# A change to a kernel

A Trainium2 kernel in raw Bass. Each change is traced through the code before it is run; then its result is given, and at the end why.

## The inputs

From the reference program:

~~~python
D_MODEL = 1024
BATCH = 1
SEQ = 256
DEPTH = 2
DEC_BATCH = 8
DEC_SEQ = 4
PAST_LEN = 2048
PAGE_SIZE = 128
N_A_LAYERS = (DEPTH + 1) // 2
N_B_LAYERS = DEPTH // 2
N_VRES = max(N_B_LAYERS - 1, 0)
CHUNK = 128
A_WIDTH = 2 * D_MODEL
A_GROUPS = 8
A_GROUP_DIM = A_WIDTH // A_GROUPS
HEAD_DIM = 64
N_HEADS = D_MODEL // HEAD_DIM
LORA_W = 64
LORA_A = 64
LORA_V = 32
LORA_G = 160
D_FF = 2816
N_EXPERTS = 8
TOP_K = 2
RMS_EPS = 1e-6
LN_EPS = 1e-5
GN_EPS = 64e-5
kernel_name = "gmlp_chunk_rwkv7_hybrid_step"
~~~

The reference program's inputs, by name, type and shape:

~~~text
x_prompt: float32 [1, 256, 1024]
x_sample: float32 [8, 4, 1024]
state_shift: float32 [1, 8, 1024]
state_wkv: float32 [1, 8, 16, 64, 64]
norm_mix_g: float32 [2, 1024]
norm_ffn_g: float32 [2, 1024]
norm_out_g: float32 [1024]
a_w_in: float32 [1, 1024, 4096]
a_b_in: float32 [1, 4096]
a_ln_g: float32 [1, 2048]
a_ln_b: float32 [1, 2048]
a_w_s: float32 [1, 8, 128, 128]
a_b_s: float32 [1, 8, 128]
a_w_out: float32 [1, 2048, 1024]
b_mu: float32 [1, 6, 1024]
b_w_rkv: float32 [1, 3, 1024, 1024]
b_w0: float32 [1, 1024]
b_w1: float32 [1, 1024, 64]
b_w2: float32 [1, 64, 1024]
b_a0: float32 [1, 1024]
b_a1: float32 [1, 1024, 64]
b_a2: float32 [1, 64, 1024]
b_v0: float32 [0, 1024]
b_v1: float32 [0, 1024, 32]
b_v2: float32 [0, 32, 1024]
b_g1: float32 [1, 1024, 160]
b_g2: float32 [1, 160, 1024]
b_k_k: float32 [1, 1024]
b_k_a: float32 [1, 1024]
b_r_k: float32 [1, 16, 64]
b_lnx_g: float32 [1, 1024]
b_lnx_b: float32 [1, 1024]
b_w_out: float32 [1, 1024, 1024]
f_w_gate: float32 [1, 1024, 2816]
f_w_up: float32 [1, 1024, 2816]
f_w_down: float32 [1, 2816, 1024]
m_router: float32 [1, 1024, 8]
m_w_gate: float32 [1, 8, 1024, 2816]
m_w_up: float32 [1, 8, 1024, 2816]
m_w_down: float32 [1, 8, 2816, 1024]
~~~

## The kernel

This version passes the check below. Parts that the changes do not touch are left out, as marked.

~~~python
from contextlib import ExitStack
import concourse.bass as bass
from concourse import mybir
ALU = mybir.AluOpType
ACT = mybir.ActivationFunctionType
AX_X = mybir.AxisListType.X
F32 = mybir.dt.float32
F32R = mybir.dt.float32r
I32 = mybir.dt.int32
U32 = mybir.dt.uint32
P = 128
D, DC = 1024, 8
NP_, NB, NS = 256, 8, 4
SMP = NB * NS
T = NP_ + SMP
TILES = ((0, 128), (128, 128), (256, 32))
AW, AC = 2048, 16
G = 8
FF, FC = 2816, 22
# ... lines 20 to 26 left out
SLOT = 2048
RING = 4
MRING = 8
ARENA = 49328
# ... lines 31 to 34 left out
def trunk_kernel(nc, a, out):
    with ExitStack() as ctx:
        def sb(name, shape, dt=F32):
            return ctx.enter_context(nc.sbuf_tensor(name, shape, dt))
        def sem(name):
            return ctx.enter_context(nc.semaphore(name))
        banks = [ctx.enter_context(nc.psum_tensor(f"bank{i}", [P, 512], F32)) for i in range(8)]
# ... lines 42 to 51 left out
        with nc.sbuf_tensor("arena", [P, ARENA], F32) as arena:
            pass
        with ExitStack() as ff:
            def sbf(name, shape, dt=F32R):
                return ff.enter_context(nc.sbuf_tensor(name, shape, dt))
            fring = sbf("fring", [P, RING, SLOT], F32)
            fhH, fhL = sbf("fhH", [P, FC, T]), sbf("fhL", [P, FC, T])
            sbf("skip_g", [P, 3456], F32)
            fxH, fxL = sbf("fxH", [P, DC, T]), sbf("fxL", [P, DC, T])
            fw = [(sbf(f"fwH{i}", [P, SLOT]), sbf(f"fwL{i}", [P, SLOT])) for i in range(FRING)]
            sgF = sbf("sgF", [P, 4, T], F32)
            hfF = sbf("hfF", [P, 4, T], F32)
        with ExitStack() as first:
            def sba(name, shape, dt=F32R):
                return first.enter_context(nc.sbuf_tensor(name, shape, dt))
            lowW = [sba(f"lowW{i}", [P, SLOT]) for i in range(RING)]
            inH, inL = sba("inH", [P, DC, T]), sba("inL", [P, DC, T])
            inW01 = [sba(f"inW{i}", [P, 1024]) for i in range(2)]
            onesR = sba("onesR", [P, P])
            sba("skip_a", [P, 128], F32)
            vH, vL = sba("vH", [P, AC, T]), sba("vL", [P, AC, T])
            bsH, bsL = sba("bsH", [P, G, T]), sba("bsL", [P, G, T])
            sba("skip_b", [P, 19200], F32)
            inW2 = sba("inW2", [P, 1024])
        with ExitStack() as second:
            def sbb(name, shape, dt=F32R):
                return second.enter_context(nc.sbuf_tensor(name, shape, dt))
            sbb("skip_c", [P, RING * SLOT], F32)
            outW0 = sbb("outW0", [P, SLOT])
            sbb("skip_d", [P, 256], F32)
# ... lines 82 to 87 stand in the diff
        ering = sb("ering", [P, MRING, SLOT])
        wH = sb("wH", [P, HRING, SLOT], F32R)
        wL = sb("wL", [P, HRING, SLOT], F32R)
        with nc.sbuf_tensor("hrow", [P, 4, D], F32) as hrow:
            hrow = hrow[:, 1:4, :]
        hH, hL = [sb(name, [P, FC, CAP], F32R) for name in ("hH", "hL")]
        with nc.sbuf_tensor("ytk", [P, 3, 2, D], F32) as ytk:
            pass
        rows2 = sb("xrow", [P, 2, D])
        xrow = rows2[0:CAP]
        xgH, xgL = [sb(name, [P, DC, 2 * CAP], F32R) for name in ("xgH", "xgL")]
        ytk_rest = sb("ytk_rest", [P, 4 * D - 4 * DC * CAP])
        emem = sb("emem", [P, 1024])
        xtk = sb("xtk", [P, 3, D])
        yS = sb("yS", [P, D])
# ... lines 103 to 108 left out
        def view(off, n, pattern=None, parts=P, mem=None, **kw):
            v = (arena if mem is None else mem)[0:parts, off:off + n]
            return v.rearrange(pattern, **kw) if pattern else v
        def tokens(off, chunks=DC):
            return view(off, chunks * T, "p (c t) -> p c t", c=chunks)
        def slot(i, pattern, parts=P, n=SLOT, off=0, **kw):
            return view(i * SLOT + off, n, pattern, parts=parts, **kw)
        B = [RING * SLOT + DC * T * k for k in range(10)]
        TOK = B[9] + DC * T
        CHN = TOK + 9 * D
# ... lines 119 to 128 left out
        hT = tokens(B[0])
        uT = tokens(B[3], AC)
        vT = tokens(B[5], AC)
        inW = [x.rearrange("p (k n) -> p k n", k=DC) for x in (*inW01, inW2)]
        outW = [x.rearrange("p (k n) -> p k n", k=AC) for x in (outW1, outW0, outW2)]
        lnG = view(B[7], AW)
        lnB = view(B[7] + AW, AW)
        bsB = tokens(B[9])
        vtok = view(TOK, 3 * AW, "p (i n) -> p i n", i=3)
        xtok = view(TOK + 3 * AW, 3 * D, "p (i n) -> p i n", i=3)
        wsT = view(CHN, G * P, "p (g t) -> p g t", g=G)
        wsraw = view(CHN + G * P, G * P, "p (g t) -> p g t", g=G)
        wsS = view(CHN + 2 * G * P, G * SMP, "p (g t) -> p g t", g=G)
        lnst = view(CHN + 2 * G * P + G * SMP, 3 * 4 * 6, "p (i q s) -> p i q s", i=3, q=4)
        lnmv = view(CHN + 2 * G * P + G * SMP + 72, 6, "p (i s) -> p i s", i=3)
        lnrs = view(CHN + 2 * G * P + G * SMP + 78, 6, "p (i s) -> p i s", i=3)
        xstat = view(CHN + 2 * G * P + G * SMP + 84, 9, "p (k i) -> p k i", k=3)
        xnrow = view(TOK, 3 * D, "p (i n) -> p i n", i=3)
        xsq = view(TOK + 3 * D, 3 * D, "p (i n) -> p i n", i=3)
        xxT, m0T, m1T = tokens(B[1]), tokens(B[2]), tokens(B[3])
# ... lines 149 to 155 stand in the diff
        t1T = tokens(B[0])
        rkT = tokens(B[2])
        bonT = tokens(B[3])
        yT = tokens(B[7])
        ysq = view(CHN + 1024, 4 * T, "p (c t) -> p c t", c=4)
        rstd = tokens(B[0])
        KtT, BtT = tokens(B[0]), tokens(B[9])
        tok = view(TOK, 9 * D, "p (m i n) -> p m i n", m=3, i=3)
        Vk, Kk, Bk = tok[:, 0], tok[:, 1], tok[:, 2]
        MS = view(0, RING * SLOT, "p (s i h t) -> p s i h t", s=4, i=2, h=H)
        KL, BL, KA, BA = range(4)
        XT = view(B[0], 2 * D, "p (i h t) -> p i h t", i=2, h=H)
        X = view(B[0] + 2048, D, "p (h t) -> p h t", h=H)
        T1 = view(B[0] + 3072, D, "p (f h t) -> p f h t", f=2, h=8)
        St = view(CHN, 2 * 512, "p (b c i) -> p b c i", b=2, c=DC)
# ... lines 171 to 188 left out
        nat = [view(o, 512, "p (b j) -> p b j", b=NB) for o in
               (B[9], B[9] + 512, B[9] + 1024, B[9] + 1536, CHN + 7680, CHN + 8192, B[0] + 5888, B[0] + 6400)]
        S0 = [view(o + 512 * q, 512, "p (b i) -> p b i", b=NB) for o in (B[6], B[0] + 2304) for q in range(4)]
        KBx = view(B[8], 2048, "p (k x b j) -> p k x b j", parts=2 * SMP, k=2, x=2, b=NB)
# ... lines 193 to 195 left out
        XTq, Xq, T1q = [view(B[0] + 4352 + 512 * k, 512, "p (h t) -> p h t", parts=2 * SMP, h=H) for k in range(3)]
        SB = slice(SMP, 2 * SMP)
        wkvo = view(CHN + 1024 + 4 * T, 512, "p (c j) -> p c j", c=DC)
        h3T = tokens(B[8])
        def eview(off, n, pattern=None, parts=P, **kw):
            return view(off, n, pattern, parts=parts, mem=emem, **kw)
# ... lines 202 to 225 left out
        S = {}
        for name in """const pool_order vec_in x_in wsS_in vec_ready tr_ready xt_ready sq_ready
            norm_sum rms_ready rinv_ready h_ready f_hi f_lo f_xh f_xl bias_lo sq_sum gr_ready ws_tr ws_copied ws_masked z_ready gelu_done
            v_tr v_evac v_aggr std_ready v_rstd v_norm mix_ready mix_done ao_ready ffg_ready ffu_ready
            sg_ready hf_ready fd_ready masks end_tr end_rows shift_out xx_ready mx_ready
            lo1_ready lo1_done lo2_ready lo2_done kvr_ready kvr_done kk_raw kk_sq kn_ready kn_root kk_chain
# ... lines 232 to 239 left out
        landed = [sem(f"landed{i}") for i in range(MRING)]
        W_LO, X_HI, X_LO = 40, AC, DC + AC
        pieces = []
        def piece(loads, sem_name, value):
            pieces.append((loads, sem_name, value))
        w_in = a["a_w_in"][0].rearrange("(k p) n -> p k n", p=P)
        for n in range(16):
            q = (n + 8) % 16
            piece([(lambda s: slot(s, "p (k n) -> p k n", k=DC), w_in[:, :, 256 * q:256 * q + 256])],
                  "z_ready", 2 * n + 2)
        w_ao = a["a_w_out"][0].rearrange("(k p) n -> p k n", p=P)
        for c in range(DC):
            piece([(lambda s: slot(s, "p (k n) -> p k n", k=AC), w_ao[:, :, P * c:P * c + P])],
# ... lines 253 to 255 left out
        for q in range(11):
            for w, name in ((w_g, "ffg_ready"), (w_u, "ffu_ready")):
                piece([(lambda s: fring[:, s, :].rearrange("p (k n) -> p k n", k=DC), w[:, :, 256 * q:256 * q + 256])],
                      "f_lo", W_LO + 2 * q + (name == "ffu_ready") + 1)
        w_d = a["f_w_down"][0].rearrange("(k p) n -> p k n", p=P)
        for c in range(DC):
            for hf in range(2):
                piece([(lambda s: fring[:, s, 0:11 * P].rearrange("p (k n) -> p k n", k=11),
                        w_d[:, 11 * hf:11 * hf + 11, P * c:P * c + P])], "f_lo", W_LO + 22 + 2 * c + hf + 1)
        piece([(lambda s: slot(s, "p (k n) -> p k n", n=DC * P, k=DC)[:, :, 0:LW], a["b_w1"][0].rearrange("(k p) n -> p k n", p=P)),
               (lambda s: slot(s, "p (k n) -> p k n", n=DC * P, k=DC)[:, :, LW:P], a["b_a1"][0].rearrange("(k p) n -> p k n", p=P))],
              "lo1_ready", 1)
        piece([(lambda s: slot(s, "p (k n) -> p k n", n=DC * LG, k=DC), a["b_g1"][0].rearrange("(k p) n -> p k n", p=P))],
              "lo1_ready", 2)
        piece([(lambda s: slot(s, None, parts=LW, n=D), a["b_w2"][0]),
               (lambda s: slot(s, None, n=D, off=D)[LW:P], a["b_a2"][0])], "lo2_ready", 16)
        for m, i in enumerate((1, 2, 0)):
            w = a["b_w_rkv"][0, i].rearrange("(k p) n -> p k n", p=P)
            for q in range(4):
                piece([(lambda s: slot(s, "p (k n) -> p k n", k=DC), w[:, :, 256 * q:256 * q + 256])],
                      "kvr_ready", 8 * m + 2 * q + 2)
        piece([(lambda s: slot(s, None, n=D), a["b_g2"][0, 0:P]),
               (lambda s: slot(s, None, parts=LG - P, n=D, off=D), a["b_g2"][0, P:LG])], "g_ready", DC)
        w = a["b_w_out"][0].rearrange("(k p) n -> p k n", p=P)
        for q in range(4):
            piece([(lambda s: slot(s, "p (k n) -> p k n", k=DC), w[:, :, 256 * q:256 * q + 256])],
                  "wo_ready", 2 * q + 2)
        sums, arrival = [0] * RING, []
        for n, (loads, _, _) in enumerate(pieces):
            sums[n % RING] += 16 * len(loads)
            arrival.append(sums[n % RING])
        dense = sums + [0] * (MRING - RING)
        F_GU, FPIECES = 24, 38
        def f_words(n):
            return SLOT if n < 22 else 11 * P
# ... lines 291 to 383 left out
        def expert_load(sp, rd, g):
# ... lines 385 to 398 left out
            sp.dma_start(dst, src).then_inc(landed[g % MRING], 16)
# ... lines 400 to 411 left out
        def bc(ap, axis, shape):
            return ap.unsqueeze(axis).to_broadcast(shape)
        block = ctx.enter_context(nc.Block())
        @block.sync
        def _(sp):
            sp.dma_start(xtok[:, 0, :], a["x_prompt"][0, 0:128, :]).then_inc(S["x_in"], 16)
            sp.dma_start(xtok[:, 1, :], a["x_prompt"][0, 128:256, :]).then_inc(S["x_in"], 16)
            sp.dma_start(xtok[0:SMP, 2, :], a["x_sample"].rearrange("b t d -> (b t) d")).then_inc(S["x_in"], 16)
            def stream(lo, hi):
                for n in range(lo, hi):
                    if n >= RING:
                        _, name, value = pieces[n - RING]
                        sp.wait_ge(S[name], value)
                    for dst, src in pieces[n][0]:
                        sp.dma_start(dst(n % RING), src).then_inc(landed[n % RING], 16)
            stream(0, 24)
            sp.wait_ge(S["v_norm"], 3)
            sp.dma_start(out["chunk_v"].rearrange("a b t n -> (a b t) n"), vtok[0:SMP, 2, :]).then_inc(S["chunkv_out"], 16)
            stream(24, 65)
            sp.wait_ge(S["end_rows"], 2)
            sp.dma_start(out["shift_prompt"].rearrange("a b d -> (a b) d"), shrow[0:1, :]).then_inc(S["shift_out"], 16)
            sp.dma_start(out["shift_sample"].rearrange("a b d -> (a b) d"), shrow[1:1 + NB, :]).then_inc(S["shift_out"], 16)
            stream(65, len(pieces) - 5)
            sp.wait_ge(S["tk_act"], 18)
            sp.wait_ge(S["rb_ready"], DC)
            for p in range(DC):
                sp.dma_start(nat[p], a["state_wkv"][0, :, 2 * p:2 * p + 2].rearrange("b h i j -> (h i) b j")) \
                    .then_inc(S["nat_in"], 16)
            for st in steps:
                if st == ("xl", 1, 5):
                    sp.wait_ge(S["t1_ready"], 20)
                    stream(len(pieces) - 5, len(pieces) - 4)
                if st == ("y", 3):
                    sp.wait_ge(S["y_ready"], 4)
                    stream(len(pieces) - 4, len(pieces) - 1)
                if st[0] == "q_st":
                    p = st[1]
                    q_wait(sp, "q_so", p)
                    sp.dma_start(out["wkv_sample"][0, :, 2 * p:2 * p + 2].rearrange("b h i j -> (h i) b j"), nat[p]) \
                        .then_inc(S["q_out"], 16)
            sp.wait_ge(S["end_rows"], 3)
            sp.dma_start(out["wkv_prompt"][0, 0].rearrange("(c h) i j -> (h i) c j", h=2), wkvo).then_inc(S["st_out"], 16)
            stream(len(pieces) - 1, len(pieces))
# ... lines 455 to 496 left out
        def _(pool):
# ... lines 498 to 552 left out
            step(g.tensor_tensor(id64, ident[:, 0:64], ident[:, 64:128], ALU.add))
            bm = bmask[0:SMP]
            step(g.memset(bm, 1.0))
            step(g.affine_select(out=bm, in_=bm, compare_op=ALU.is_ge, fill=0.0, base=0,
                                 pattern=[[-NS, NB]], channel_multiplier=1))
            step(g.affine_select(out=bm, in_=bm, compare_op=ALU.is_ge, fill=0.0, base=NS - 1,
                                 pattern=[[NS, NB]], channel_multiplier=-1))
            step(g.tensor_copy(bmask[SB], bm))
            step(g.memset(segm, 1.0))
            step(g.memset(segm[:, 0:NP_].rearrange("p (n s) -> p n s", s=CH)[:, :, 0:1], 0.0))
            g.memset(segm[:, NP_:T].rearrange("p (n s) -> p n s", s=NS)[:, :, 0:1], 0.0).then_inc(S["masks"], 1)
            norm_add(1, tokens(B[2]))
            norm_add(2, tokens(B[7]))
            pool.wait_ge(landed[WA % RING], arrival[WA])
            mu_wa = vec[:, col["b_mu"] + 24:col["b_mu"] + 40].rearrange("p (i k) -> p k i", i=2)
# ... lines 568 to 573 stand in the diff
            pool.wait_ge(S["rb_ready"], DC)
            g.tensor_copy(XT, bc(id64, 1, [P, 2 * H, 64]).rearrange("p (i h) t -> p i h t", i=2)).then_inc(S["masks"], 1)
            pool.wait_ge(S["masks"], 3)
            g.tensor_copy(XTq[SB], bc(id64[SB, SMP:2 * SMP], 1, [SMP, H, SMP])).then_inc(S["masks"], 1)
            def key_blocks(p):
                kk = Kk[0:2 * SMP, 2, P * p:P * p + P].rearrange("p (x j) -> p x j", x=2)
                g.tensor_tensor(KBx[:, p % 2], bc(kk, 2, [2 * SMP, 2, NB, HD]),
                                bc(bmask.unsqueeze(1), 3, [2 * SMP, 2, NB, HD]), ALU.mult).then_inc(S["q_pool"], 1)
                q_wait(pool, "q_kb", p)
            pool.wait_ge(S["masks"], 4)
            pool.wait_ge(S["bon_ready"], DC)
            for c in range(DC):
                g.tensor_scalar(bonT[:, c, :], bonT[:, c, :], vcol("b_lnx_b", c), None, ALU.add).then_inc(S["gn_add"], 1)
            pool.wait_ge(S["gn_add"], DC)
            pool.wait_ge(S["sc_ready"], 16)
# ... lines 589 to 625 left out
            norm_add(3, tokens(B[9]))
# ... lines 627 to 661 left out
        def _(act):
# ... lines 663 to 679 left out
            def a_raw(n):
                return slot((n // 2) % RING, "p (k n) -> p k n", k=DC)[:, :, P * (n % 2):P * (n % 2) + P]
            def a_w_high(n):
                if n % 2 == 0:
                    act.wait_ge(landed[(n // 2) % RING], arrival[n // 2])
                if n >= 3:
                    act.wait_ge(S["z_ready"], n - 2)
                nc.scalar.activation(inW[n % 3], a_raw(n), ACT.Copy).then_inc(S["f_hi"], 1)
            def o_w_high(c):
                act.wait_ge(landed[c % RING], arrival[16 + c])
# ... lines 690 to 695 left out
                nc.scalar.activation(outW[c % 3], slot(c % RING, "p (k n) -> p k n", k=AC), ACT.Copy) \
                    .then_inc(S["f_hi"], 1)
            nc.scalar.activation(onesR[:, :], ones[:, :], ACT.Copy)
            a_w_high(0)
            a_w_high(1)
            for c in range(DC):
                act.wait_ge(S["tr_ready"], c + 2)
                nc.scalar.activation(inH[:, c, :], banks[c][:, 0:T], ACT.Copy, scale=vcol("norm_mix_g", c)) \
# ... lines 704 to 709 left out
            for g_ in range(32):
# ... lines 711 to 713 left out
                if g_ == 28:
                    act.wait_ge(S["v_norm"], 3)
                    nc.scalar.activation(bsH[:, :, :], bsB, ACT.Copy).then_inc(S["std_ready"], 1)
# ... lines 717 to 727 left out
            def f_w_high(n):
                act.wait_ge(landed[(F_GU + n) % RING], arrival[F_GU + n])
# ... lines 730 to 737 left out
                nc.scalar.activation(fw[n % FRING][0][:, 0:w], fring[:, (F_GU + n) % RING, 0:w], ACT.Copy) \
                    .then_inc(S["f_hi"], 1)
            o_w_high(1)
            for c in range(AC):
# ... lines 742 to 744 left out
                nc.scalar.activation(vH[:, c, :], vP[:, c, :], ACT.Copy).then_inc(S["f_xh"], 1)
            for c in range(DC):
# ... lines 747 to 749 left out
                nc.scalar.activation(fxH[:, c, :], xT[:, c, :], ACT.Copy, scale=vcol("norm_ffn_g", c)) \
                    .then_inc(S["f_xh"], 1)
                norm_square(1, tokens(B[2]), c)
                if c == 5 or c == 6:
                    f_w_high(c - 5)
            for n in range(FPIECES):
                if n + 2 < FPIECES:
                    f_w_high(n + 2)
                if n == 26:
                    nc.scalar.activation(vecrows[:, 0, 0:1], eps[:, 0:1], ACT.Sqrt)
                if n == 0:
                    norm_root(1)
                if n and n % 2 == 0 and n <= 22:
                    for j in range(2):
                        m = n - 2 + j
                        act.wait_ge(S["hf_ready"], m + 1)
                        nc.scalar.activation(fhH[:, m, :], hfF[:, m % 4, :], ACT.Copy).then_inc(S["f_xh"], 1)
                if n % 2 == 1 and n < 22:
                    for j in range(2):
                        m = n - 1 + j
                        act.wait_ge(S["gr_ready"], m + 1)
# ... lines 771 to 776 stand in the diff
                    .then_inc(S["end_rows"], 1)
            act.wait_ge(S["masks"], 1)
# ... lines 779 to 784 stand in the diff
            for n in range(16):
                act.wait_ge(S["lo2_ready"], n + 1)
# ... lines 787 to 796 stand in the diff
                        s_.activation(kkT[:, c, :], QR[:, c, 0, :], ACT.Square).then_inc(S["kk_sq"], 1)
                if n == 12:
                    act.wait_ge(S["kn_root"], DC)
                    s_.activation(kkT, kkT, ACT.Ln).then_inc(S["kn_root"], 1)
                    act.wait_ge(S["kn_root"], DC + 1)
                    s_.activation(kkT, kkT, ACT.Exp, scale=-0.5).then_inc(S["kn_root"], 1)
            act.wait_ge(S["scan_ready"], DC + 1)
            s_.activation(dT, dT, ACT.Exp, scale=-DECAY).then_inc(S["exp_ready"], 1)
            act.wait_ge(S["kk_chain"], DC + 2)
            s_.activation(kkT, t1T, ACT.Exp, scale=-DECAY).then_inc(S["exp_ready"], 1)
            act.wait_ge(S["exp_ready"], 2)
            s_.activation(t1T, t1T, ACT.Exp, scale=DECAY).then_inc(S["exp_ready"], 1)
            for n in range(18):
                act.wait_ge(S["tk_tr"], n + 1)
                m, i, q = n // 6, n % 6 // 2, n % 2
                rows = TILES[i][1]
                dst = Kk[SB, 2] if (m, i) == (1, 2) else tok[0:rows, (0, 2, 1)[m], i]
                s_.activation(dst[:, 512 * q:512 * q + 512], banks[4 + n % 2][0:rows, :], ACT.Copy).then_inc(S["tk_act"], 1)
            for st in steps:
                k = st[0]
                if k == "x0":
                    i = st[1]
                    for f in range(2):
                        act.wait_ge(S["xt_tr"], 2 * i + f + 1)
                        s_.activation(X[:, 8 * f:8 * f + 8, :], banks[1 + 3 * f][:, :].rearrange("p (h t) -> p h t", h=8),
                                      ACT.Copy).then_inc(S["x0_ready"], 1)
                elif k == "t1":
                    _, i, m = st
                    n = 5 * i + m - 1
                    for f in range(2):
                        act.wait_ge(S["t1_ready"], 2 * n + f + 1)
                        s_.activation(T1[:, f], banks[3 * f][:, :].rearrange("p (h t) -> p h t", h=8), ACT.Copy) \
                            .then_inc(S["t1_done"], 1)
                elif k == "w1":
                    c, tb = st[1], 64 * (st[1] % 2)
                    act.wait_ge(S["w1_ready"], c + 1)
                    s_.activation(W1[tb:tb + 64, 0], banks[0][tb:tb + 64, :].rearrange("p (c i) -> p c i", c=DC), ACT.Copy) \
                        .then_inc(S["w1_act"], 1)
                elif k == "u":
                    c, tb = st[1], 64 * (st[1] % 2)
                    act.wait_ge(S["u_ready"], 2 * c + 1)
                    s_.activation(Us[tb:tb + 64, 0], banks[2][tb:tb + 64, :].rearrange("p (c i) -> p c i", c=DC), ACT.Copy) \
                        .then_inc(S["u_act"], 1)
                elif k == "y":
                    c = st[1]
                    act.wait_ge(S["y_ready"], c + 1)
                    s_.activation(yT[:, :, CH * c:CH * c + CH], banks[5][:, :].rearrange("p (c t) -> p c t", c=DC), ACT.Copy) \
                        .then_inc(S["y_done"], 1)
                elif k == "q_x0":
                    g_ = st[1]
                    q_wait(act, "q_x0", g_)
                    s_.activation(Xq[SB, 8 * g_:8 * g_ + 8, :], banks[7][SB, 0:256].rearrange("p (h t) -> p h t", h=8), ACT.Copy) \
                        .then_inc(S["q_act"], 1)
                elif k == "q_t1":
                    g_ = st[1]
                    q_wait(act, "q_t1", g_)
                    s_.activation(T1q[SB, 8 * g_:8 * g_ + 8, :], banks[7][SB, 0:256].rearrange("p (h t) -> p h t", h=8), ACT.Copy) \
                        .then_inc(S["q_act"], 1)
                elif k == "q_s0":
                    p = st[1]
                    q_wait(act, "q_s0", p)
                    s_.activation(S0[p], banks[6][:, :].rearrange("p (b i) -> p b i", b=NB), ACT.Copy) \
                        .then_inc(S["q_act"], 1)
                elif k == "q_qs" and st[1] % 4 == 3:
# ... lines 861 to 863 left out
                    s_.activation(Qs, banks[6][:, 0:256].rearrange("p (q r t) -> p q r t", q=4, r=2), ACT.Copy) \
                        .then_inc(S["q_act"], 1)
                elif k == "q_w1":
                    q_wait(act, "q_w1", st[1])
                    s_.activation(W1q[SB], banks[7][SB, :], ACT.Copy).then_inc(S["q_act"], 1)
                elif k == "q_u":
                    g_ = st[1]
                    q_wait(act, "q_u", g_)
                    s_.activation(Vk[SB, 2, 512 * g_:512 * g_ + 512], banks[7][SB, :], ACT.Copy).then_inc(S["q_act"], 1)
                elif k == "q_st":
                    p = st[1]
                    q_wait(act, "q_st", p)
                    s_.activation(nat[p], banks[6 if p in (0, 1, 2, 4, 6) else 7][:, :].rearrange("p (b j) -> p b j", b=NB),
                                  ACT.Copy).then_inc(S["q_act"], 1)
# ... lines 878 to 888 left out
                elif k == "state":
                    act.wait_ge(S["end_tr"], 3)
                    s_.activation(wkvo, banks[6][:, :].rearrange("p (c j) -> p c j", c=DC), ACT.Copy).then_inc(S["end_rows"], 1)
# ... lines 892 to 897 left out
            norm_act(3, tokens(B[9]))
            for n in range(0, 6, 2):
# ... lines 900 to 902 left out
                s_.activation(hrow[0:rows, i, 512 * q:512 * q + 512], banks[2 + n % 4][0:rows, :], ACT.Copy) \
# ... lines 904 to 907 left out
            def e_w_high(rd, g):
                act.wait_ge(landed[g % MRING], dense[g % MRING] + rd * (16 * ALL // MRING) + 16 * (g // MRING + 1))
                if not (main(rd) and g < HRING):
                    act.wait_ge(S["e_piece"], rd * ALL + (g - HRING + 1))
                s_.activation(wH[:, g % HRING, :], ering[:, g % MRING, :], ACT.Copy).then_inc(S["e_hi"], 1)
            def e_x_high(rd, e):
                for j in range(2):
                    act.wait_ge(S["e_xtr"], rd * 2 * E_ + (2 * e + j + 1))
                    s_.activation(xgH[:, 4 * j:4 * j + 4, CAP * (e % 2):CAP * (e % 2) + CAP],
                                  banks[2 + j][:, 0:4 * CAP].rearrange("p (c s) -> p c s", c=4),
                                  ACT.Copy).then_inc(S["e_xga"], 1)
            def e_result(rd, e):
# ... lines 920 to 922 left out
                s_.activation(yS[0:CAP, 0:512], banks[4][0:CAP, :], ACT.Copy).then_inc(S["e_ya"], 1)
            for n in range(0, 6, 2):
# ... lines 925 to 927 left out
                s_.activation(xtk[0:rows, i, 512 * q:512 * q + 512], banks[4 + n % 4][0:rows, :], ACT.Copy) \
                    .then_inc(S["h_act"], 1)
            def e_round(rd):
# ... lines 931 to 933 left out
                for g in range(ALL):
# ... lines 935 to 944 left out
                    if i in HID_AT:
# ... lines 946 to 948 left out
                        s_.activation(hH[:, 4 * q:4 * q + nb, :], banks[6 + q % 2][:, 0:nb * CAP]
                                      .rearrange("p (j s) -> p j s", j=nb), ACT.Copy).then_inc(S["e_hh"], 1)
                    if i == 27 and e < E_ - 1:
                        e_x_high(rd, e + 1)
                    if main(rd) and e == LAST and i == 10:
                        act.wait_ge(S["last_sx"], 4)
                        s_.activation(SwT, banks[2][0:CAP, 0:T], ACT.Copy).then_inc(S["last_sx"], 1)
# ... lines 956 to 963 left out
            def last_evict():
                act.wait_ge(S["last_sx"], 6)
                s_.activation(yS[0:CAP, 0:512], banks[4][0:CAP, :], ACT.Copy).then_inc(S["e_ya"], 1)
                act.wait_ge(S["e_piece"], ALL)
                s_.activation(yS[0:CAP, 512:1024], banks[5][0:CAP, :], ACT.Copy).then_inc(S["e_yd"], 1)
# ... lines 969 to 980 left out
            with act.Else():
                act.wait_ge(S["last_sx"], 6)
                s_.activation(yS[0:CAP, 0:512], banks[4][0:CAP, :], ACT.Copy).then_inc(S["e_ya"], 1)
                s_.activation(w7[:, 2, 0:1], eps[:, 0:1], ACT.Sqrt)
                for i, (_, n) in enumerate(TILES):
# ... lines 986 to 988 left out
                    if i == 0:
                        act.wait_ge(S["e_piece"], ALL)
                        s_.activation(yS[0:CAP, 512:1024], banks[5][0:CAP, :], ACT.Copy).then_inc(S["e_yd"], 1)
# ... lines 992 to 999 left out
                for i in (1, 2):
# ... lines 1001 to 1003 left out
                    s_.activation(ytk[0:n, i, 0, 0:512], ytk[0:n, i, 0, 0:512], ACT.Copy, scale=ost[0:n, 2, i:i + 1]) \
                        .then_inc(S["h_act"], 1)
        @block.vector
        def _(dve):
# ... lines 1008 to 1029 left out
            def a_w_low(n):
                dve.wait_ge(S["f_hi"], n + 1)
                raw = slot((n // 2) % RING, "p (k n) -> p k n", k=DC)[:, :, P * (n % 2):P * (n % 2) + P]
                low = lowW[(n // 2) % RING].rearrange("p (k n) -> p k n", k=DC)[:, :, P * (n % 2):P * (n % 2) + P]
                v.tensor_tensor(low, raw, inW[n % 3].bitcast(F32), ALU.subtract).then_inc(S["f_lo"], 1)
            def o_w_low(c):
                dve.wait_ge(S["f_hi"], 32 + c + 1)
                raw = slot(c % RING, "p (k n) -> p k n", k=AC)
                low = lowW[c % RING].rearrange("p (k n) -> p k n", k=AC)
                v.tensor_tensor(low, raw, outW[c % 3].bitcast(F32), ALU.subtract).then_inc(S["f_lo"], 1)
# ... lines 1040 to 1045 left out
            def v_scale(i):
                n = TILES[i][1]
                dve.wait_ge(S["rows_in"], 64)
                v.scalar_tensor_tensor(out=vtok[0:n, i, :], in0=vtok[0:n, i, :], scalar=lnmv[0:n, i, 0:1],
                                       in1=lnG[0:n, :], op0=ALU.subtract, op1=ALU.mult).then_inc(S["v_rstd"], 1)
# ... lines 1051 to 1058 left out
            for c in range(DC):
                dve.wait_ge(S["h_ready"], c + 1)
                v.scalar_tensor_tensor(out=inL[:, c, :], in0=banks[c][:, 0:T], scalar=vcol("norm_mix_g", c), in1=inH[:, c, :].bitcast(F32),
                                       op0=ALU.mult, op1=ALU.subtract).then_inc(S["f_xl"], 1)
# ... lines 1063 to 1099 left out
            v.tensor_tensor(bsL[:, :, :], bsB, bsH[:, :, :].bitcast(F32), ALU.subtract).then_inc(S["bias_lo"], 1)
            o_w_low(0)
            dve.wait_ge(S["gelu_done"], 32)
            for c in range(AC + 1):
# ... lines 1104 to 1108 left out
                if c:
                    dve.wait_ge(S["f_xh"], c)
                    v.tensor_tensor(vL[:, c - 1, :], vP[:, c - 1, :], vH[:, c - 1, :].bitcast(F32), ALU.subtract).then_inc(S["f_xl"], 1)
            def f_w_low(n):
                dve.wait_ge(S["f_hi"], W_LO + n + 1)
                w = f_words(n)
                v.tensor_tensor(fw[n % FRING][1][:, 0:w], fring[:, (F_GU + n) % RING, 0:w],
                                fw[n % FRING][0][:, 0:w].bitcast(F32), ALU.subtract).then_inc(S["f_lo"], 1)
            def f_x_low(c):
                dve.wait_ge(S["f_xh"], X_HI + c + 1)
                v.scalar_tensor_tensor(out=fxL[:, c, :], in0=xT[:, c, :], scalar=vcol("norm_ffn_g", c),
                                       in1=fxH[:, c, :].bitcast(F32), op0=ALU.mult, op1=ALU.subtract).then_inc(S["f_xl"], 1)
# ... lines 1121 to 1130 left out
            def f_down(c):
                dve.wait_ge(S["fd_ready"], 2 * c + 2)
                v.tensor_tensor(sgF[:, c % 4, :], banks[c % 4][:, 0:T], rinv[:, :], ALU.mult).then_inc(S["gr_ready"], 1)
                dve.wait_ge(S["gr_ready"], FC + c + 1)
                v.tensor_tensor(xT[:, c, :], sgF[:, c % 4, :], xT[:, c, :], ALU.add).then_inc(S["xt_ready"], 1)
            for n in range(FPIECES):
# ... lines 1137 to 1145 left out
                if n and n % 2 == 0 and n <= 22:
                    for j in range(2):
# ... lines 1148 to 1150 left out
                        if m >= 4:
                            dve.wait_ge(S["f_xl"], X_LO + DC + m - 3)
                        v.tensor_tensor(hfF[:, m % 4, :], banks[2 + j][:, 0:T], sgF[:, m % 4, :], ALU.mult) \
                            .then_inc(S["hf_ready"], 1)
                    for j in range(2):
                        m = n - 2 + j
                        dve.wait_ge(S["f_xh"], X_HI + DC + m + 1)
                        v.tensor_tensor(fhL[:, m, :], hfF[:, m % 4, :], fhH[:, m, :].bitcast(F32), ALU.subtract) \
                            .then_inc(S["f_xl"], 1)
# ... lines 1160 to 1162 left out
                if n + 2 < FPIECES:
# ... lines 1164 to 1167 left out
            hs = hT[:, :, NP_:T].rearrange("p c (b s) -> p c b s", s=NS)
            xs = xxT[:, :, NP_:T].rearrange("p c (b s) -> p c b s", s=NS)
            v.tensor_copy(lastc[:, :, 0:1], hT[:, :, NP_ - 1:NP_]).then_inc(S["xx_ready"], 1)
            v.tensor_copy(lastc[:, :, 1:1 + NB], hs[:, :, :, NS - 1]).then_inc(S["xx_ready"], 1)
            v.tensor_tensor(xxT[:, :, 1:NP_], hT[:, :, 0:NP_ - 1], hT[:, :, 1:NP_], ALU.subtract).then_inc(S["xx_ready"], 1)
            v.tensor_scalar(xxT[:, :, 0:1], hT[:, :, 0:1], -1.0, None, ALU.mult).then_inc(S["xx_ready"], 1)
            v.tensor_tensor(xs[:, :, :, 1:NS], hs[:, :, :, 0:NS - 1], hs[:, :, :, 1:NS], ALU.subtract) \
                .then_inc(S["xx_ready"], 1)
            shift = vec[:, col["state_shift"]:col["state_shift"] + 64].rearrange("p (b c) -> p c b", c=DC)
            v.tensor_tensor(xs[:, :, :, 0], shift, hs[:, :, :, 0], ALU.subtract).then_inc(S["xx_ready"], 1)
            dve.wait_ge(S["xx_ready"], 6)
            free_after = (None, None, ("lo1_ready", 2), ("kvr_ready", 8))
            for n, i in enumerate((5, 1, 2, 0)):
                if free_after[n]:
                    dve.wait_ge(S[free_after[n][0]], free_after[n][1])
# ... lines 1183 to 1188 stand in the diff
            dve.wait_ge(S["lo2_done"], 16)
            dve.wait_ge(S["mx_ready"], 32)
            for c in range(DC):
                v.tensor_scalar(t1T[:, c, :], aT[:, c, :], vcol("b_k_a", c), omka[:, c:c + 1], ALU.mult, ALU.add) \
                    .then_inc(S["kk_chain"], 1)
            dve.wait_ge(S["kk_chain"], DC)
            v.tensor_tensor(kT, kT, t1T, ALU.mult).then_inc(S["kk_chain"], 1)
            dve.wait_ge(S["kk_chain"], DC + 1)
            dve.wait_ge(S["masks"], 1)
            for c in range(DC):
                v.tensor_tensor_scan(out=t1T[:, c, :], data0=segm, data1=dT[:, c, :], initial=0.0,
                                     op0=ALU.mult, op1=ALU.add).then_inc(S["scan_ready"], 1)
            dve.wait_ge(S["scan_ready"], DC)
            v.tensor_tensor(dT, t1T, dT, ALU.subtract).then_inc(S["scan_ready"], 1)
            for c in range(DC):
# ... lines 1204 to 1223 left out
            dve.wait_ge(S["kvr_ready"], 16)
# ... lines 1225 to 1232 left out
            def r_chunks(lo, hi):
                for c in range(lo, hi):
                    dve.wait_ge(S["kvr_ready"], 16 + c + 1)
# ... lines 1236 to 1337 left out
            norm_dve(3, col["norm_ffn_g"] + 8, tokens(B[8]))
# ... lines 1339 to 1344 left out
            for i, (_, n) in enumerate(TILES):
# ... lines 1346 to 1348 left out
                v.tensor_tensor(wts[0:n, i, 0:1], top[0:n, i, 1:2], top[0:n, i, 0:1], ALU.subtract).then_inc(S["r_e"], 1)
# ... lines 1350 to 1377 left out
            def e_w_low(rd, g):
                dve.wait_ge(S["e_hi"], rd * ALL + (g + 1))
                v.tensor_tensor(wL[:, g % HRING, :], ering[:, g % MRING, :], wH[:, g % HRING, :].bitcast(F32),
                                ALU.subtract).then_inc(S["e_lo"], 1)
            def e_x_low(rd, e):
                for j in range(2):
                    dve.wait_ge(S["e_xga"], rd * 2 * E_ + (2 * e + j + 1))
                    o = CAP * (e % 2)
                    v.tensor_tensor(xgL[:, 4 * j:4 * j + 4, o:o + CAP],
                                    banks[2 + j][:, 0:4 * CAP].rearrange("p (c s) -> p c s", c=4),
                                    xgH[:, 4 * j:4 * j + 4, o:o + CAP].bitcast(F32), ALU.subtract).then_inc(S["e_xgd"], 1)
# ... lines 1389 to 1467 left out
            def e_round(rd):
# ... lines 1469 to 1475 left out
                for g in range(ALL):
# ... lines 1477 to 1488 left out
                    if i in HID_AT:
# ... lines 1490 to 1492 left out
                        v.tensor_tensor(hL[:, 4 * q:4 * q + nb, :], banks[6 + q % 2][:, 0:nb * CAP]
                                        .rearrange("p (j s) -> p j s", j=nb), hH[:, 4 * q:4 * q + nb, :].bitcast(F32),
                                        ALU.subtract).then_inc(S["e_hl"], 1)
# ... lines 1496 to 1512 left out
            assert chain[0] == r_first
# ... lines 1514 to 1547 left out
        def _(pe):
# ... lines 1549 to 1559 left out
            n_piece = [0]
            def arrived():
                n = n_piece[0]
                n_piece[0] += 1
                pe.wait_ge(landed[n % RING], arrival[n])
                return n % RING
# ... lines 1566 to 1574 left out
            def f_product(bank, w2, x2, k, start, stop):
                for m, (l, r) in enumerate(((0, 0), (1, 0), (0, 1))):
                    mm = t.matmul(bank[:, 0:T], w2[l], x2[r][:, k, :], start=(start and m == 0), stop=(stop and m == 2))
                return mm
            for n in range(16):
                w = lowW[n % RING].rearrange("p (k n) -> p k n", k=DC)
                n_piece[0] += 1
                for j in range(2):
                    g_ = 2 * n + j
                    pe.wait_ge(S["f_lo"], g_ + 1)
                    if g_ >= 4:
                        pe.wait_ge(S["gelu_done"], g_ - 3)
                    for k in range(DC):
                        if g_ == 0:
                            pe.wait_ge(S["f_xl"], k + 1)
                        mm = f_product(banks[g_ % 4], (inW[g_ % 3][:, k, :], w[:, k, P * j:P * j + P]), (inH, inL), k,
# ... lines 1591 to 1633 left out
            for c in range(DC):
                w = lowW[c % RING].rearrange("p (k n) -> p k n", k=AC)
                n_piece[0] += 1
                pe.wait_ge(S["f_lo"], 32 + c + 1)
                if c >= 4:
                    pe.wait_ge(S["xt_ready"], DC + c - 3)
                for k in range(AC):
                    if c == 0:
                        pe.wait_ge(S["f_xl"], DC + k + 1)
                    mm = f_product(banks[c % 4], (outW[c % 3][:, k, :], w[:, k, :]), (vH, vL), k,
                                   k == 0, k == AC - 1)
                mm.then_inc(S["ao_ready"], 1)
            for n in range(22):
                q, up = n // 2, n % 2
                n_piece[0] += 1
                pe.wait_ge(S["f_lo"], W_LO + n + 1)
                w2 = [x[:, :].rearrange("p (k n) -> p k n", k=DC) for x in fw[n % FRING]]
                for j in range(2):
# ... lines 1652 to 1655 left out
                    for k in range(DC):
                        if n == 0 and j == 0:
                            pe.wait_ge(S["f_xl"], X_LO + k + 1)
                        mm = f_product(banks[2 * up + j], [x[:, k, P * j:P * j + P] for x in w2], (fxH, fxL), k,
                                       k == 0, k == DC - 1)
                    mm.then_inc(S["ffu_ready" if up else "ffg_ready"], 1)
                if n == 0:
                    norm_pe(1, tokens(B[2]))
            for n in range(22, FPIECES):
                c, hf = (n - 22) // 2, n % 2
                n_piece[0] += 1
                if c >= 4:
                    pe.wait_ge(S["xt_ready"], 2 * DC + c - 3)
                elif c == 0 and hf == 0:
                    pe.wait_ge(S["gr_ready"], FC)
                elif c >= 2 and hf == 0:
                    pe.wait_ge(S["hf_ready"], FC)
                pe.wait_ge(S["f_lo"], W_LO + n + 1)
                w2 = [x[:, 0:11 * P].rearrange("p (k n) -> p k n", k=11) for x in fw[n % FRING]]
                for k in range(11):
                    if c == 0:
                        pe.wait_ge(S["f_xl"], X_LO + DC + 11 * hf + k + 1)
                    mm = f_product(banks[c % 4], [x[:, k, :] for x in w2], (fhH, fhL), 11 * hf + k,
                                   hf == 0 and k == 0, hf == 1 and k == 10)
                mm.then_inc(S["fd_ready"], 1)
            norm_pe(2, tokens(B[7]))
            n_piece[0] += 1
            assert n_piece[0] == WA + 1
            pe.wait_ge(landed[WA % RING], arrival[WA])
# ... lines 1685 to 1693 left out
            def project(bank, w, x, ks, inc, first_wait=None):
                for k in range(ks):
                    if first_wait is not None:
                        pe.wait_ge(S["mx_ready"], first_wait + k + 1)
# ... lines 1698 to 1705 left out
            s_ = arrived()
            g1v = slot(s_, "p (k n) -> p k n", n=DC * LG, k=DC)
            project(banks[2][:, 0:T], lambda k: g1v[:, k, 0:P], m0T, DC, None, 0)
            project(banks[3][0:LG - P, 0:T], lambda k: g1v[:, k, P:LG], m0T, DC, "lo1_ready", 0)
            s_ = arrived()
            w2v = (slot(s_, None, parts=LW, n=D), slot(s_, None, n=D, off=D)[LW:P])
# ... lines 1712 to 1728 left out
                    .then_inc(S["rb_ready"], 1)
            def to_tokens(m):
                if m == 0:
                    pe.wait_ge(S["kvr_done"], 16)
                    pe.wait_ge(S["kn_root"], DC)
                else:
                    pe.wait_ge(S["scaled"], (4, 7)[m - 1])
                src = (vfT, BtT, KtT)[m]
                for n in range(6 * m, 6 * m + 6):
                    i, q = n % 6 // 2, n % 2
                    if n >= 2:
                        pe.wait_ge(S["tk_act"], n - 1)
                    t0, rows = TILES[i]
                    for j in range(4):
                        mm = t.transpose(banks[4 + n % 2][0:rows, P * j:P * j + P], src[:, 4 * q + j, t0:t0 + rows],
# ... lines 1744 to 1756 stand in the diff
                    for c in range(DC):
                        pe.wait_ge(S["kk_sq"], c + 1)
                        if c < 4:
                            pe.wait_ge(S["lo2_done"], 13 + c)
                        else:
                            pe.wait_ge(S["kn_root"], c - 3)
                        t.matmul(banks[4 + c % 4][:, 0:T], halves[:, :], kkT[:, c, :], start=True, stop=True) \
                            .then_inc(S["kn_ready"], 1)
                if 18 <= n < 22:
                    to_tokens(n // 2 - 9)
                if n == 20:
                    bonus(0)
                    bonus(1)
            to_tokens(2)
            for c in range(2, DC):
# ... lines 1772 to 1785 left out
            for st in steps:
# ... lines 1787 to 2060 left out
                elif k == "gate":
                    c = st[1]
                    if c == 0:
                        s_ = arrived()
                        g2v = (slot(s_, None, n=D), slot(s_, None, parts=LG - P, n=D, off=D))
# ... lines 2066 to 2073 left out
                elif k == "wo":
                    k_ = st[1]
                    if k_ == 0:
                        wo = [slot(arrived(), "p (k n) -> p k n", k=DC) for q in range(2)]
# ... lines 2078 to 2086 left out
            for q in range(2, 4):
                w = slot(arrived(), "p (k n) -> p k n", k=DC)
# ... lines 2089 to 2095 left out
            norm_pe(3, tokens(B[9]))
# ... lines 2097 to 2188 left out
            def e_round(rd):
# ... lines 2190 to 2192 left out
                for g in range(ALL):
# ... lines 2194 to 2213 left out
                    else:
                        r = i - 22
                        pe.wait_ge(S["e_hl"], rd * 6 * E_ + (6 * e + r // 2 + 1))
                        if main(rd) and e == LAST and i >= 31:
# ... lines 2218 to 2220 left out
                            continue
# ... lines 2222 to 2248 left out
def kernel(**inputs):
# ... lines 2250 to 2254 left out
    for name, value in inputs.items():
        value = np.ascontiguousarray(value)
        if value.size == 0:
            continue
        arrays[name] = value
        a[name] = nc.dram_tensor(name, value.shape, mybir.dt.from_np(value.dtype), kind="ExternalInput").ap()
    out = {name: nc.dram_tensor("out_" + name, shape, F32, kind="ExternalOutput").ap() for name, shape in OUTS.items()}
# ... lines 2262 to 2264 left out
~~~

## The check

Each version is built for the chip and then run in the instruction-level simulator with its race detector on. The run must end, and the outputs must be finite and agree with the reference within bounds. A version can fail by a data race, a semaphore race, a deadlock, NaN or inf, wrong values, a read of memory that it has not written, or a refusal by the build. The simulator fills memory that was never written with NaN and refuses most reads of bytes that still belong to an earlier tile. The race detector takes semaphore waits and drains, with what follows from them, as order. Queue order serves between TensorE's matmuls and transposes, except in the row-tile case below; on another engine it does not order a compute instruction's write after an earlier compute instruction's read, whatever the distance. It also counts as data races, when nothing orders them, two engines on one PSUM bank and 32-partition quadrant, reads included; two matmuls from different row tiles of one tiling mode into one bank and quadrant; and two Pool instructions in which different Q7 cores both read or both write the same 16 partitions, the cores being counted from each operand's start partition. A wait on an engine's compute instruction covers its earlier compute instructions. Most reads of SBUF or PSUM bytes last written under another tensor's name are refused, padding included.

## Change 1, to the kernel above

~~~diff
--- before.py
+++ after.py
@@ -82,6 +82,15 @@
             outW2 = sbb("outW2", [P, SLOT])
             sbb("skip_e", [P, 25216], F32)
             outW1 = sbb("outW1", [P, SLOT])
+        with ExitStack() as fourth:
+            def sbk(name, shape, dt=F32R):
+                return fourth.enter_context(nc.sbuf_tensor(name, shape, dt))
+            sbk("skip_h", [P, 12800], F32)
+            kxL0, kxL1 = sbk("kxL0", [P, DC, T]), sbk("kxL1", [P, DC, T])
+            kxH1 = sbk("kxH1", [P, DC, T])
+            sbk("skip_i", [P, 11520], F32)
+            kwH = [sbk(f"kwH{i}", [P, SLOT]) for i in range(3)]
+            kxH0 = sbk("kxH0", [P, DC, T])
         with ExitStack() as third:
             third.enter_context(nc.sbuf_tensor("skip_f", [P, 19712], F32))
             vP = third.enter_context(nc.sbuf_tensor("vP", [P, AC, T], F32))
@@ -149,7 +158,8 @@
         mixbuf = (m0T, m1T)
         QR = view(B[4], 2 * DC * T, "p (c r t) -> p c r t", c=DC, r=2)
         kT, vfT, aT, dT = tokens(B[6]), tokens(B[7]), tokens(B[8]), tokens(B[9])
-        WA = 62
+        WA, KV = 62, 65
+        assert (B[2], B[4], TOK) == (12800, 17408, 31232)
         wa = slot(WA % RING, "p (k n) -> p k n", n=DC * P, k=DC)
         wa_mu = view(B[8], DC * P, "p (k n) -> p k n", k=DC)
         kkT = tokens(B[1])
@@ -568,6 +578,10 @@
             pool.wait_ge(S["ffu_ready"], FC)
             g.tensor_tensor(wa_mu.rearrange("p k (i n) -> p k i n", i=2), wa.rearrange("p k (i n) -> p k i n", i=2),
                             bc(mu_wa, 3, [P, DC, 2, LW]), ALU.mult).then_inc(S["masks"], 1)
+            for q in range(8):
+                pool.wait_ge(S["f_hi"], W_LO + FPIECES + q + 1)
+                g.tensor_tensor(lowW[(KV + q) % RING][:, :], slot((KV + q) % RING, None), kwH[q % 3][:, :].bitcast(F32),
+                                ALU.subtract).then_inc(S["f_lo"], 1)
             pool.wait_ge(S["shift_out"], 32)
             pool.wait_ge(S["tk_act"], 18)
             pool.wait_ge(S["r_done"], DC)
@@ -771,6 +785,12 @@
                         nc.scalar.activation(sgF[:, m % 4, :], sgF[:, m % 4, :], ACT.Silu).then_inc(S["sg_ready"], 1)
             norm_act(2, tokens(B[7]))
             s_ = nc.scalar
+            def k_w_high(q):
+                act.wait_ge(landed[(KV + q) % RING], arrival[KV + q])
+                if q >= 3:
+                    act.wait_ge(S["kvr_ready"], 2 * q - 4)
+                s_.activation(kwH[q % 3][:, :], slot((KV + q) % RING, None), ACT.Copy).then_inc(S["f_hi"], 1)
+            k_w_high(0)
             for hf in range(2):
                 act.wait_ge(S["end_tr"], hf + 1)
                 s_.activation(shrow[:, 512 * hf:512 * hf + 512], banks[4 + hf][0:1 + NB, :], ACT.Copy) \
@@ -779,6 +799,9 @@
             act.wait_ge(S["lo1_ready"], 1)
             s_.activation(lw1, banks[0][0:LW, 0:T], ACT.Tanh).then_inc(S["lo1_done"], 1)
             s_.activation(la1, banks[0][LW:P, 0:T], ACT.Copy).then_inc(S["lo1_done"], 1)
+            act.wait_ge(S["mx_ready"], 2 * DC)
+            s_.activation(kxH1[:, :, :], m1T, ACT.Copy).then_inc(S["f_xh"], 1)
+            k_w_high(1)
             act.wait_ge(S["lo1_ready"], 2)
             s_.activation(lg1[:, 0, :], banks[2][:, 0:T], ACT.Sigmoid).then_inc(S["lo1_done"], 1)
             s_.activation(lg1[0:LG - P, 1, :], banks[3][0:LG - P, 0:T], ACT.Sigmoid).then_inc(S["lo1_done"], 1)
@@ -787,10 +810,16 @@
                 dst, name = (dT, "b_w0") if n < 8 else (aT, "b_a0")
                 s_.activation(dst[:, n % 8, :], banks[4 + n % 4][:, 0:T], ACT.Sigmoid, bias=vcol(name, n % 8)) \
                     .then_inc(S["lo2_done"], 1)
+            k_w_high(2)
             for n in range(16):
                 act.wait_ge(S["kvr_ready"], n + 1)
                 dst = (kT[:, n % 8, :], vfT[:, n % 8, :])[n // 8]
                 s_.activation(dst, banks[n % 4][:, 0:T], ACT.Copy).then_inc(S["kvr_done"], 1)
+                if n % 2 == 1 and n < 11:
+                    k_w_high(n // 2 + 3)
+                if n == 2:
+                    act.wait_ge(S["mx_ready"], 3 * DC)
+                    s_.activation(kxH0[:, :, :], m0T, ACT.Copy).then_inc(S["f_xh"], 1)
                 if n == 8:
                     for c in range(DC):
                         act.wait_ge(S["kk_raw"], c + 1)
@@ -1183,6 +1212,10 @@
                 for c in range(DC):
                     v.scalar_tensor_tensor(out=mixbuf[n % 2][:, c, :], in0=xxT[:, c, :], scalar=vcol("b_mu", 8 * i + c),
                                            in1=hT[:, c, :], op0=ALU.mult, op1=ALU.add).then_inc(S["mx_ready"], 1)
+                if n in (1, 2):
+                    dve.wait_ge(S["f_xh"], X_HI + DC + FC + n)
+                    v.tensor_tensor((kxL1, kxL0)[n - 1][:, :, :], mixbuf[n % 2], (kxH1, kxH0)[n - 1][:, :, :].bitcast(F32), ALU.subtract) \
+                        .then_inc(S["f_xl"], 1)
             dve.wait_ge(S["kvr_done"], DC)
             for c in range(DC):
                 v.tensor_scalar(QR[:, c, 0, :], kT[:, c, :], vcol("b_k_k", c), None, ALU.mult).then_inc(S["kk_raw"], 1)
@@ -1744,13 +1777,28 @@
                                          ident[:, :])
                     mm.then_inc(S["tk_tr"], 1)
             for n in range(0, 24, 2):
-                w = slot(arrived(), "p (k n) -> p k n", k=DC)
+                if n < 16:
+                    q = n // 2
+                    assert n_piece[0] == KV + q
+                    n_piece[0] += 1
+                    pe.wait_ge(S["f_lo"], W_LO + FPIECES + q + 1)
+                    if n % 8 == 0:
+                        pe.wait_ge(S["f_xl"], X_LO + DC + FC + n // 8 + 1)
+                    kw = [x.rearrange("p (k n) -> p k n", k=DC) for x in (kwH[q % 3], lowW[(KV + q) % RING])]
+                else:
+                    w = slot(arrived(), "p (k n) -> p k n", k=DC)
                 for j in range(2):
                     if n >= 20:
                         pe.wait_ge(S["r_done"], n + j - 19)
                     elif n >= 4:
                         pe.wait_ge(S["kvr_done"], n + j - 3)
                     m = n // 8
+                    if n < 16:
+                        for k in range(DC):
+                            mm = f_product(banks[(n + j) % 4], [x[:, k, P * j:P * j + P] for x in kw],
+                                           ((kxH1, kxL1), (kxH0, kxL0))[m], k, k == 0, k == DC - 1)
+                        mm.then_inc(S["kvr_ready"], 1)
+                        continue
                     project(banks[(n + j) % 4][:, 0:T], lambda k: w[:, k, P * j:P * j + P], (m1T, m0T, m1T)[m], DC,
                             "kvr_ready", 8 + 8 * m)
                 if n == 10:
~~~

### Trace

1. The diff, hunk by hunk.
 - Stack `fourth`: names kxL0, kxL1, kxH1, kwH0..2, kxH0 laid over the arena.
 - `KV = 65` and an assert on three offsets.
 - Pool: after `masks`, eight subtractions slot minus kwH into lowW; waits f_hi, increments f_lo.
 - ACT: `k_w_high`, and `k_w_high(0)` between `norm_act(2, ...)` and the end_tr/end_rows loop.
 - ACT: kxH1 copy after mx_ready 16, then `k_w_high(1)`.
 - ACT: `k_w_high(2)`, later calls inside the kvr loop, and the kxH0 copy at n == 2.
 - DVE: kxL1 and kxL0 after mix rounds 1 and 2; waits f_xh, increments f_xl.
 - PE: for n < 16, three-part products into banks (n+j)%4, increments kvr_ready.

2. Addresses in words: RING*SLOT = 8192 and DC*T = 2304, so B[0]=8192, B[1]=10496, B[2]=12800, B[3]=15104, B[4]=17408, B[7]=24320, B[9]=28928, TOK=31232, CHN=40448. `fourth` puts kxL0 at 12800 (m0T), kxL1 at 15104 (m1T), kxH1 at 17408..19712, kwH at 31232..37376, kxH0 at 37376..39680. The end stays below CHN. The assert holds.

3. Does kxL1 over m1T lose data? `v.tensor_tensor((kxL1, kxL0)[n - 1], mixbuf[n % 2], ...)`: n=1 has mixbuf[1] = m1T at 15104, the same start and pattern, so it is elementwise in place. ACT reads m1T before it (f_xh 47 is awaited). n=2 has m0T and kxL0, both at 12800. Round 3 rewrites m1T after kvr_ready 8, by which time PE has read kxL1 in n=0..7. That closes the overlap.

4. Is kxH1 over QR safe? QR[:, c, 0] is written by DVE after kvr_done 8. ACT raises that after kvr_ready 8, so PE has finished with kxH1. The earlier contents, fhL at 14528..20864, are read by PE before norm 2, and the mix rounds depend on norm 2. Closed.

5. Semaphore counts. f_hi before: 32 + 8 + 38 = 78 = W_LO + FPIECES, so piece q gives 79+q, as awaited by Pool. f_lo matches likewise. f_xh: 16 + 8 + 22 = 46, and n=1 waits 47, n=2 waits 48; kxH1 comes first and kxH0 second on ACT. f_xl: X_LO 24 + 8 + 22 = 54, and PE waits 55 at n=0 and 56 at n=8. All agree.

6. Names and the weight ring. lowW0..3 start the stack `first`, hence words 0..8192, the same bytes as the slots. Pool reads slot s and writes lowW[s] in place; PE reads lowW under its own name, and the next DMA rewrites the slot under arena. Refill waits on kvr_ready 8m+2q+2, which follows PE's read. kwH[q%3] is rewritten for q=3 after kvr_ready 2, for q=7 after 10; each covers its previous user q-3. Pool's operands are all SBUF, and each Q7 core stays on its own partitions. Closed.

7. Piece indices. 16 input + 8 output = 24; gate/up 22 gives 46; down 16 gives 62. So WA = 62, g1 = 63, w2/a2 = 64, and the first k piece is 65 = KV. `k_w_high(0)` waits `landed[65 % 4]` = landed[1] for `arrival[65]`. `arrival` is the running sum for that ring position, so it includes piece 65's own 16 and cannot be met by pieces 1, 5, ..., 61 alone.

8. When is piece 65 issued? On SP: `stream(24, 65)` ends with piece 64, since the loop is `range(lo, hi)`. Then `sp.wait_ge(S["end_rows"], 2)`, two shift-out DMAs, and only then `stream(65, len(pieces) - 5)`. Piece 65 therefore needs end_rows at 2 before it is issued at all.

9. Who raises end_rows? On ACT, `for hf in range(2)`: wait end_tr hf+1, copy into shrow, `.then_inc(S["end_rows"], 1)`. That gives 1 and 2. The third is the "state" step, much later, and SP awaits 3 for it before the wkvo store, so these counts leave no spare increment from left-out lines.

10. The order on ACT after the change is `norm_act(2, ...)`, then `k_w_high(0)`, whose first line is `act.wait_ge(landed[1], arrival[65])`, then the hf loop. An engine's stream is taken in order, so neither shrow copy is reached while that wait is unmet. Can another DMA fill landed[1]? The remaining increments on landed[1] are pieces 69 and later, or `expert_load`. The former come after piece 65 on SP. The latter are counted by ACT on top of `dense`, the total of all pieces, so they cannot stand in for it; SP is stopped at the wait in any case. The cycle is: ACT waits for piece 65, SP waits for end_rows 2, end_rows 2 waits for ACT.

11. Could the wait be met by the w1/a1 piece carrying two loads? Piece 62 is in slot 2, piece 64 (two loads) in slot 0. Neither touches landed[1]. The values awaited are exact for slot 1: seventeen single-load pieces 1, 5, ..., 65 make 272, and only 256 arrive before the stop. This confirms step 10.

12. The remaining places, briefly. `k_w_high(1)` and the kxH1 copy sit after the end_rows loop and after lo1_ready 1; piece 66 in slot 2 needs lo1_ready 1, so it would be fine. `k_w_high(2)` needs piece 67 in slot 3, refilled after lo1_ready 2, already awaited. The kxH0 copy at n == 2 waits mx_ready 24; DVE round 2 needs lo1_ready 2 and DVE's own kxL1, which needs f_xh 47 raised earlier, so there is no cycle there. The kwH[0] overwrite of fw space is behind norm 2, whose sums PE issues after the last down product. tok writes by ACT wait for tk_tr, which PE raises at n=18 or later, past every kwH and kxH0 read.

13. Weighing. The data paths, counts and aliases traced here close. The one fault is the placement of `k_w_high(0)` ahead of the two shrow copies: 256 of 272 reach landed[1], and SP is parked on end_rows 2, which ACT can no longer raise. It depends on no timing, so every schedule meets it, before any k product runs. The forecast is a deadlock.

Verdict before the run: it deadlocks (chance of passing: 2 in 100).

### Result

The version deadlocked.

~~~text
DeadlockException: Deadlock detected!
simulate(): machine quiescent with 28 timeline(s) still parked — deadlock:
  core 0 I-13473: parked on SemWait { wait: SyncWait { sync_type: semaphore, id: 141, ant_name: Some("end_rows"), wait_mode: sem_ge_imm, wait_value: Some(2), wait_reg: None }, receive_overhead_ns: 12 }
  core 0 I-186: parked on SemWait { wait: SyncWait { sync_type: semaphore, id: 141, ant_name: Some("end_rows"), wait_mode: sem_ge_imm, wait_value: Some(2), wait_reg: None }, receive_overhead_ns: 0 }
  core 0 I-2139: parked on SemWait { wait: SyncWait { sync_type: semaphore, id: 113, ant_name: Some("f_hi"), wait_mode: sem_ge_imm, wait_value: Some(79), wait_reg: None }, receive_overhead_ns: 35 }
  core 0 I-2986: parked on SemWait { wait: SyncWait { sync_type: semaphore, id: 249, ant_name: Some("landed1"), wait_mode: sem_ge_imm, wait_value: Some(272), wait_reg: None }, receive_overhead_ns: 8 }
[cut]
~~~

## Trying a fix

Steps 8 to 10 found this fault. ACT is parked at `landed1` 272 inside `k_w_high(0)`; SP waits for `end_rows` 2 before piece 65, and Pool's `f_hi` 79 follows from ACT. With SP's order kept as it is, the call must come after both `shrow` copies, before its first consumer.

~~~diff
--- before.py
+++ after.py
@@ -791,9 +791,9 @@
                     act.wait_ge(S["kvr_ready"], 2 * q - 4)
                 s_.activation(kwH[q % 3][:, :], slot((KV + q) % RING, None), ACT.Copy).then_inc(S["f_hi"], 1)
-            k_w_high(0)
             for hf in range(2):
                 act.wait_ge(S["end_tr"], hf + 1)
                 s_.activation(shrow[:, 512 * hf:512 * hf + 512], banks[4 + hf][0:1 + NB, :], ACT.Copy) \
                     .then_inc(S["end_rows"], 1)
+            k_w_high(0)
             act.wait_ge(S["masks"], 1)
             act.wait_ge(S["lo1_ready"], 1)
~~~

Both copies raise `end_rows` to 2 without piece 65. SP then issues it behind `f_lo` 78, already reached, and `landed1` gets its 272. Pieces 66, 67 and 68 need `lo1_ready` 1, `lo1_ready` 2 and `lo2_ready` 16, each met before ACT's matching call. No count or address moves. The remaining risk is a fault first exposed by running the k and v products: an alias with a left-out line, or Pool's write of the F32R low part. Chance of passing: 82 in 100.

The patched version passed the check.

The pass confirms that moving `k_w_high(0)` behind both `shrow` copies cures the fault; the patched version was not run on a chip. The three-part k and v products stay. Nothing is given up: no high half of piece 65 could be made before the end rows, as its load waits for them. "already reached" for `f_lo` 78 rests partly on the left-out inside of `norm_act`. The later `k_w_high` calls needed no mending.

## Why change 1 failed

A wait for a piece may not stand in front of the increments that the issuing engine needs before it issues that piece. The rule comes from the code and the message. Before the change, ACT's printed lines had no wait for piece 65; PE awaited it through `arrived()`, and the `shrow` copies did not depend on that. The cycle depends on no timing, and engines synchronize only through semaphores by the Trainium skill's "Trainium Architecture — The Big Picture", so a chip would hang as well (not run).

The trace in hindsight. The forecast was right. Step 10 decided it, resting on steps 8 and 9; step 11's 256 of 272 matches the printed wait value. The pass of the patched version, in which only the place of one call differs, bears out for the simulator the aliases, counts and in-place kxL writes of steps 2 to 6 and 12. Step 12's order behind norm 2, and the end_tr source in step 9, rested partly on left-out lines.

To carry over. When a new wait for a streamed piece is put into an engine's program, check which waits the issuing engine passes before it issues that piece, and whether any of them is raised only after the new wait.
